# A change to a kernel

A Trainium2 kernel in raw Bass. Each change is traced through the code before it is run; then its result is given, and at the end why.

## The inputs

From the reference program:

~~~python
D_MODEL = 1024
BATCH = 1
SEQ = 256
DEPTH = 2
GRID_W = 64
CTX_LEN = 256
HEAD_DIM = 64
BLOCK = 128
MLP_GROUPS = 4
MLP_WIDTH = MLP_GROUPS * HEAD_DIM
WIN_HEADS = 4
WIN_KV = 2
WINDOW = 128
GLB_HEADS = 4
GLB_KV = 2
RET_HEADS = 4
RET_VDIM = HEAD_DIM
N_BRANCH = 4
BRANCH_W = 256
ROPE_BASE = 10000.0
D_FF = 2816
N_EXPERTS = 8
TOP_K = 2
D_FF_EXPERT = 1792
N_DENSE = (DEPTH + 1) // 2
N_MOE = DEPTH // 2
EPS = 1e-6
NEG_INF = -1e30
IN_SPLITS = (2 * MLP_WIDTH,
             WIN_HEADS * HEAD_DIM, WIN_KV * HEAD_DIM, WIN_KV * HEAD_DIM,
             GLB_HEADS * HEAD_DIM, GLB_KV * HEAD_DIM, GLB_KV * HEAD_DIM,
             RET_HEADS * HEAD_DIM, RET_HEADS * HEAD_DIM, RET_HEADS * RET_VDIM, RET_HEADS * RET_VDIM,
             N_BRANCH * D_MODEL)
IN_WIDTH = sum(IN_SPLITS)
kernel_name = 'hybrid_parallel_mixer_dit'
~~~

The reference program's inputs, by name, type and shape:

~~~text
x: float32 [1, 256, 1024]
c: float32 [1, 1024]
ctx: float32 [1, 256, 1024]
c_ctx: float32 [1024]
w_mod: float32 [2, 1024, 6144]
b_mod: float32 [2, 6144]
g_norm1: float32 [2, 1024]
g_norm2: float32 [2, 1024]
w_in: float32 [2, 1024, 6656]
mlp_g_v: float32 [2, 4, 64]
mlp_w_s: float32 [2, 4, 128, 128]
mlp_b_s: float32 [2, 4, 128]
win_q_norm: float32 [2, 64]
win_k_norm: float32 [2, 64]
win_sink: float32 [2, 4]
glb_q_norm: float32 [2, 64]
glb_k_norm: float32 [2, 64]
ret_decay: float32 [2, 2, 4]
ret_gn: float32 [2, 4, 64]
w_branch: float32 [2, 4, 256, 1024]
w_out: float32 [2, 1024, 1024]
ffn_w1: float32 [1, 1024, 2816]
ffn_w3: float32 [1, 1024, 2816]
ffn_w2: float32 [1, 2816, 1024]
router_w: float32 [1, 1024, 8]
router_b: float32 [1, 8]
moe_w1: float32 [1, 8, 1024, 1792]
moe_w3: float32 [1, 8, 1024, 1792]
moe_w2: float32 [1, 8, 1792, 1024]
~~~

## The kernel

This version passes the check below. Parts that the changes do not touch are left out, as marked.

~~~python
from contextlib import ExitStack
import numpy as np
import concourse.bass as bass
from concourse import mybir
F32 = mybir.dt.float32
F32R = mybir.dt.float32r
ALU = mybir.AluOpType
ACT = mybir.ActivationFunctionType
AX_X = mybir.AxisListType.X
P = 128
D = 1024
KC = D // P
SEQ = 256
CTX = 256
TOK = SEQ + CTX
NBLK = TOK // P
LBLK = SEQ // P
HD = 64
NH = 4
DEPTH = 2
MIX_W = 2560
COL_U, COL_V = 0, 256
COL_WQ, COL_WK, COL_WV = 512, 768, 896
COL_GQ, COL_GK, COL_GV = 1024, 1280, 1408
COL_RQ, COL_RK, COL_RV, COL_RG = 1536, 1792, 2048, 2304
OUT_COLS = (COL_U, COL_WQ, COL_GQ, COL_RQ)
# ... lines 27 to 29 left out
NEXP = 8
EPS = 1e-6
SCALE = HD ** -0.5
BIG = 1e30
UNIT = 2048
UC = UNIT // KC
MIX_UNITS = MIX_W // UC
GROUPS = D // UC
GROUP_UNITS = NBR + 1
OUT_UNITS = D // UC
# ... lines 40 to 45 left out
FFN_PARTS = (12, 10)
EXP_CHUNKS = DFE // P
EXP_UNITS = EXP_CHUNKS + KC
# ... lines 49 to 51 left out
HALF = UNIT // 2
UPPER_FIRST = (1, 0)
RING = 3
assert GU % RING == 0 and UNIT == 2 * D
UNITS0 = MIX_UNITS + GROUPS * GROUP_UNITS + OUT_UNITS + sum(FFN_PARTS) + 2 * KC
SH1, SC1, G1, SH2, SC2, G2 = range(6)
# ... lines 58 to 63 stand in the diff
    return sum(2 * len(attention_items(x)) for x in range(layer)) + mixer * len(attention_items(layer))
def heads_before(layer, m):
    return layer * 20 + 6 * m
def build_program(nc, t):
    with ExitStack() as ctx:
# ... lines 69 to 72 left out
        def at(name, shape, dt, offset):
            return nc.alloc_sbuf_tensor_at(name, shape, dt, offset=offset)
# ... lines 75 to 80 left out
        def sem(name):
            return ctx.enter_context(nc.semaphore(name))
# ... lines 83 to 85 left out
        xT = sb("xT", [P, KC, TOK])
        hhi = sb("hhi", [P, KC, TOK], F32R)
        hlo = sb("hlo", [P, KC, TOK], F32R)
        region = place["at"]
        mix = sb("mix", [P, NBLK, MIX_W])
        headsT = sb("headsT", [HD, 8, TOK])
        acchi = at("acchi", [P, KC, TOK], F32R, region)
        acclo = at("acclo", [P, KC, TOK], F32R, region + 4 * KC * TOK)
        hidhi = at("hidhi", [P, 12 * TOK], F32R, region)
        hidlo = at("hidlo", [P, 12 * TOK], F32R, region + 4 * 12 * TOK)
        modring = at("modring", [P, MOD_RING, KC, UC], F32, region)
        gates = at("gates", [P, NBR, 2, TOK], F32, region + 4 * NBLK * MIX_W)
        region2 = place["at"]
        brhi = sb("brhi", [P, KC, TOK], F32R)
# ... lines 100 to 105 stand in the diff
        expT = at("expT", [P, 2, TOK], F32, region2 + 4 * 4096)
        kdec = at("kdec", [P, 2, NBLK, NH * HD], F32, region2 + 4 * 5120)
        wsrow = at("wsrow", [P, NH, P], F32, region2 + 4 * 7168)
        wsT = at("wsT", [P, NH, P], F32, region2 + 4 * 7680)
# ... lines 110 to 136 left out
        before = at("before", [P, 2, P], F32, region2 + 4 * 6464)
# ... lines 138 to 146 left out
        tmp = sb("tmp", [P, 2, TOK])
        stateB = at("stateB", [HD, 3, NH * HD], F32, place["at"] - 4 * 2 * TOK)
        decay = sb("decay", [P, DEPTH, NH, P])
        ident = sb("ident", [P, P])
        ones = sb("ones", [P, P])
# ... lines 152 to 158 left out
        mod = sb("mod", [P, DEPTH, 6, KC, 2])
        gsc = sb("gsc", [P, DEPTH, 2, KC, 2])
        wmask = sb("wmask", [P, 2, P])
        axial = sb("axial", [P, 2, LBLK, 32])
        rot = sb("rot", [P, 2, NBLK, 32])
        qkw = sb("qkw", [P, DEPTH, 4, HD])
        gv = sb("gv", [P, DEPTH, NH * HD])
# ... lines 166 to 169 left out
        stat = sb("stat", [P, 3, 24])
# ... lines 171 to 173 left out
        psA = ctx.enter_context(nc.psum_tensor("psA", [P, 4, 512], F32))
        psB = ctx.enter_context(nc.psum_tensor("psB", [P, 4, 512], F32))
# ... lines 176 to 189 left out
        setup_copied = sem("setup_copied")
# ... lines 191 to 196 left out
        x_placed = sem("x_placed")
# ... lines 198 to 200 left out
        w_used = sem("w_used")
        dve_step = sem("dve_step")
        act_step = sem("act_step")
        out_stored = sem("out_stored")
        out_placed = sem("out_placed")
# ... lines 206 to 211 stand in the diff
        h_ready = sem("h_ready")
        h_split = sem("h_split")
        L = range(DEPTH)
        mix_taken = [sem(f"mix_taken{l}") for l in L]
        ws_turned = sem("ws_turned")
        ws_copied = sem("ws_copied")
        v_normed = sem("v_normed")
# ... lines 219 to 222 left out
        head_placed = sem("head_placed")
# ... lines 224 to 246 left out
        out_taken = [sem(f"out_taken{l}") for l in L]
# ... lines 248 to 250 left out
        down_taken = [sem(f"down_taken{k}") for k in range(3)]
# ... lines 252 to 290 left out
        first_mix = [0, UNITS0]
        first_group = [u + MIX_UNITS for u in first_mix]
        first_out = [u + GROUPS * GROUP_UNITS for u in first_group]
        first_ffn = [u + OUT_UNITS for u in first_out]
        first_part = [first_ffn[0], first_ffn[0] + FFN_PARTS[0] + KC]
        first_exp = first_ffn[1]
        ROOTS = 6
        NORM1, ROOT_V, ROOT_W, ROOT_G, ROOT_GN, NORM2 = range(ROOTS)
# ... lines 299 to 337 left out
            def square(n, slot, w, col, at_zero=False):
                dst = raw[:, slot].rearrange("p (c n) -> p c n", c=KC)
                src = w.rearrange("(c p) n -> p c n", p=P)
                half = KC // 2
                unit_loads(n, slot, (dst[:, half:KC], src[:, half:KC, ds(col, UC)]), (dst[:, 0:half], src[:, 0:half, ds(col, UC)]),
                           at_zero)
# ... lines 344 to 444 left out
        def _(pe):
            def mm(out, lhsT, rhs, start=True, stop=True):
                return nc.tensor.matmul(out, lhsT, rhs, start=start, stop=stop)
            def mm3(out, a, b, start, stop):
                mm(out, a[0], b[0], start, False)
                mm(out, a[0], b[1], False, False)
                return mm(out, a[1], b[0], False, stop)
            def w(slot, col, n):
                return whi[:, slot, col:col + n], wlo[:, slot, col:col + n]
            def h(k, a, b):
                return hhi[:, k, a:b], hlo[:, k, a:b]
# ... lines 456 to 458 left out
            nc.tensor.transpose(psB[:, 0, P:P + 24], rows2[:], ident[0:24, 0:24]).then_inc(setup_turned, 1)
            for c in range(KC):
                if c >= 4:
                    pe.wait_ge(x_placed, c - 3)
# ... lines 463 to 479 left out
            for g in range(EARLY_GROUPS):
                if g >= 2:
                    pe.wait_ge(mod_copied, g - 1)
                for x in range(2):
                    u = 2 * g + x
                    pe.wait_ge(mod_landed[u % MOD_RING], 16 * (u // MOD_RING + 1))
                    mod_multiply(psB[0:2, 2 + g % 2, x * UC:(x + 1) * UC], modring[:, u % MOD_RING]).then_inc(mod_used, 1)
# ... lines 487 to 500 stand in the diff
                for j in range(2):
                    for k in range(KC):
                        last = mm3(psA[:, 2 * pair + j, 0:T], w(slot, k * UC + j * P, P), b(k), k == 0, k == KC - 1)
                return last
            def turn_heads(l, m, heads, col):
                pe.wait_ge(heads_ready, 3 * l + m + 1)
                for j in range(heads):
                    if j >= 4:
                        pe.wait_ge(head_placed, heads_before(l, m) + j - 3)
                    for b in range(NBLK):
                        last = nc.tensor.transpose(psA[0:HD, j % 4, b * P:(b + 1) * P],
                                                   mix[:, b, col + j * HD:col + (j + 1) * HD], ident[:])
                    last.then_inc(head_turned, 1)
                pe.wait_ge(head_placed, heads_before(l, m) + heads)
            def mod_half(l, x):
                n = l * MOD_GROUPS + EARLY_GROUPS + x // 4
# ... lines 517 to 522 left out
            def attention(l, m, vcol):
# ... lines 524 to 526 left out
                for step in range(n + 2):
                    if step < n:
# ... lines 529 to 532 left out
                        mm(psB[:, i % 2, 0:nk], headsT[:, hd, b * P:(b + 1) * P],
                           headsT[:, NH + hd // 2, k0:k0 + nk]).then_inc(scores_ready, 1)
# ... lines 535 to 562 left out
            def retention(l):
# ... lines 564 to 580 left out
                for b in range(blocks_of(l)):
# ... lines 582 to 589 left out
                    for d, state in enumerate((stateF, stateB)):
                        if before[b][d] is not None:
                            for hd in range(NH):
                                last = mm(psB[:, b % 2, d * 256 + hd * HD:d * 256 + (hd + 1) * HD],
# ... lines 594 to 610 stand in the diff
                        arrived(i * 2 + (at_unit + (chunks + s)))
                        pe.wait_ge(down_taken[k], i * 2 + (down_done + s + 1))
                        for c in range(chunks):
# ... lines 614 to 637 stand in the diff
                    last = nc.tensor.transpose(psB[:, 0, g * P:(g + 1) * P], wsrow[:, g, :], ident[:])
                last.then_inc(ws_turned, 1)
                pe.wait_ge(ws_copied, l + 1)
                pe.wait_ge(v_normed, l + 1)
                for g in range(NH):
                    last = mm(psB[:, 1 + g // 2, (g % 2) * 256:(g % 2 + 1) * 256], wsT[:, g, :],
                              mix[:, :, COL_V + g * HD:COL_V + (g + 1) * HD])
                last.then_inc(mlp_mixed, 1)
                turn_heads(l, 0, 6, COL_WQ)
                pe.wait_ge(mlp_done, l + 1)
                attention(l, 0, COL_WV)
                turn_heads(l, 1, 6, COL_GQ)
                attention(l, 1, COL_GV)
                turn_heads(l, 2, 8, COL_RQ)
                retention(l)
                pe.wait_ge(branches_ready, l + 1)
                for c in range(KC):
                    if c >= 4:
                        pe.wait_ge(br_lo[l], c - 3)
                    col = OUT_COLS[c // 2] + (c % 2) * P
# ... lines 658 to 661 left out
                with pe.Fori(0, GROUPS // 2) as i:
                    for j in range(2 * GROUP_UNITS):
# ... lines 664 to 668 left out
                        else:
                            for c in range(2):
                                for br in range(NBR):
                                    pe.wait_ge(proj_taken[l], i * (4 * NBR) + ((2 * g + c) * NBR + br + 1))
                                    for k in (2 * br, 2 * br + 1):
                                        last = mm3(psB[:, br, 0:T], w(j % 2, k * UC + c * P, P),
                                                   (brhi[:, k, 0:T], brlo[:, k, 0:T]), k == 2 * br, k == 2 * br + 1)
                                    if (c, br) != (1, NBR - 1):
                                        last.then_inc(proj_ready[l], 1)
# ... lines 678 to 688 stand in the diff
                        if k:
# ... lines 690 to 695 stand in the diff
                            for half, part in enumerate((hhi, hlo)):
                                last = mm(psB[:, 1, b * NEXP:(b + 1) * NEXP], part[:, k, b * P:(b + 1) * P].bitcast(F32),
# ... lines 698 to 707 left out
                    pe.wait_ge(out_taken[l], OUT_UNITS + 2)
# ... lines 709 to 714 left out
                    pe.wait_ge(tok_lo, 2 * LBLK)
# ... lines 716 to 725 left out
                    def gather(half, n):
# ... lines 727 to 730 left out
                        part = (tokhi, toklo)[half]
# ... lines 732 to 847 left out
        def _(act):
            step = Steps(act, act_step)
            def f(out, in_, func, **k):
                return nc.scalar.activation(out, in_, func, **k)
            def hi_part(n, slot):
                for h in UPPER_FIRST:
                    act.wait_ge(raw_landed[slot][h], 8 * n + (16 - 8 * slot))
                    part = slice(h * HALF, (h + 1) * HALF)
                    f(whi[:, slot, part], raw[:, slot, part], ACT.Copy).then_inc(hi_ready, 1)
            def next_hi(n, slot):
                act.wait_ge(w_used, n + 1)
                hi_part(n + 2, slot)
            for l in range(DEPTH):
                act.sem_inc(mix_taken[l], 2)
                act.sem_inc(gates_taken[l], 2)
            act.wait_ge(setup_copied, 1)
# ... lines 864 to 866 left out
            f(lgx[:, 1, :], lgx[:, 1, :], ACT.Ln, bias=1.0).then_inc(lg_steps, 1)
# ... lines 868 to 871 left out
            for l in range(DEPTH):
                for hd in range(NH):
# ... lines 874 to 876 left out
                    for d in range(2):
                        col = (l * 2 + d) * NH + hd
                        last = f(tmp[:, n % 2, d * P:(d + 1) * P], rel[:, d, :], ACT.Exp, scale=lgx[:, 2, col:col + 1])
                    last.then_inc(decay_exp, 1)
# ... lines 881 to 898 stand in the diff
                    act.wait_ge(head_turned, heads_before(l, m) + j + 1)
                    f(headsT[:, j, :], psA[0:HD, j % 4, :], ACT.Copy).then_inc(head_placed, 1)
            def attention(l, m):
                items = attention_items(l)
                n = len(items)
                for t_ in range(n + 1):
                    if t_ < n:
# ... lines 906 to 914 left out
                    if t_ >= 1:
# ... lines 916 to 920 left out
                        f(expT[:, i % 2, 0:nk], psA[:, i % 2, 0:nk], ACT.Copy).then_inc(probs_placed, 1)
            def feed_forward(k, chunks, T, at_unit, up_done):
                with act.Fori(0, chunks // 2) as i:
                    for s in range(2):
# ... lines 925 to 941 stand in the diff
                    hi_part(1, 1)
                for u in range(MIX_UNITS):
# ... lines 944 to 950 stand in the diff
                place_heads(l, 0, 6)
                attention(l, 0)
                root(l * ROOTS + ROOT_G, stat[:, 0, 0:NBLK * 6])
                place_heads(l, 1, 6)
                attention(l, 1)
                place_heads(l, 2, 8)
                root(l * ROOTS + ROOT_GN, stat[:, 0, 0:T // P * NH])
                for c in range(KC):
                    act.wait_ge(br_turned[l], c + 1)
                    f(brhi[:, c, 0:T], psA[:, c % 4, 0:T], ACT.Copy).then_inc(br_hi[l], 1)
                with act.Fori(0, GROUPS // 2) as i:
                    for j in range(2 * GROUP_UNITS):
                        g, u = divmod(j, GROUP_UNITS)
                        next_hi(i * (2 * GROUP_UNITS) + (first_group[l] + j), j % 2)
                        if u == 0:
# ... lines 966 to 980 stand in the diff
                    act.dma_start(rb[:], t["router_b"].broadcast_to([P, NEXP])).then_inc(router_landed, 16)
                    act.dma_start(eidx[:], t["k_eidx"]).then_inc(router_landed, 16)
# ... lines 983 to 987 left out
                    f(stat[:, 0, 4:6], stat[:, 0, 2:4], ACT.Exp).then_inc(gap_exp, 1)
                    for n in range(2 * LBLK):
                        act.wait_ge(tok_turned, n + 1)
                        f(tokhi[:, n // 2, (n % 2) * 512:(n % 2 + 1) * 512], psA[:, n, :], ACT.Copy).then_inc(tok_hi, 1)
                    act.wait_ge(most_ready, 1)
                    fullest = act.value_load(most_i[0:1, 0:1], min_val=0, max_val=SEQ)
                    def ehi_part(e, u):
                        s_ = u % RING
                        for h in UPPER_FIRST:
                            act.wait_ge(eraw_landed[s_][h], e * (16 * GU // RING) + 16 * (u // RING + 1))
                            part = slice(h * HALF, (h + 1) * HALF)
                            f(ehi[:, s_, part], eraw[:, s_, part], ACT.Copy).then_inc(ehi_ready, 1)
                    def place_up(e, i):
                        act.wait_ge(eup_turned, e * UPS + (i + 1))
                        f(eupT_hi[:, 2 * i:2 * i + 2, :].rearrange("p c n -> p (c n)"), psA[:, 2, 0:2 * P], ACT.Copy).then_inc(eupT_hi_ready, 1)
                    def place_gathered(half, n):
                        act.wait_ge(gathered, n * 2 + (half + 1))
                        f((ghi, glo)[half][:].rearrange("p c n -> p (c n)"), psB[:, 0:2, :].rearrange("p a n -> p (a n)"),
                          ACT.Copy).then_inc(gathered_placed, 1)
                    def gathered_expert(e):
                        first = isinstance(e, int) and e == 0
                        final = isinstance(e, int) and e == NEXP - 1
# ... lines 1010 to 1051 left out
        def _(dve):
            step = Steps(dve, dve_step)
            V = nc.vector
            def tt(out, a, b, op):
                return V.tensor_tensor(out, a, b, op)
# ... lines 1057 to 1061 left out
            def split(hi, lo, x):
                step(V.tensor_copy(hi, x))
                return tt(lo, x, hi.bitcast(F32), ALU.subtract)
# ... lines 1065 to 1085 left out
            for n in range(DEPTH * NH):
# ... lines 1087 to 1090 left out
                tt(decay[:, l, hd, :], tmp[:, n % 2, 0:P], tmp[:, n % 2, P:2 * P], ALU.add).then_inc(decay_used, 1)
# ... lines 1092 to 1095 left out
            dve.wait_ge(setup_copied, 1)
            modcols = mod[:].rearrange("p l s c w -> p (l s c) w")
            def copy_rows(n, where, bank):
                V.tensor_copy(modrows[where][:, n % 2 if isinstance(n, int) else 0, :], bank).then_inc(mod_copied, 1)
            def add_bias(n, bank):
                dve.wait_ge(mod_turned, n + 1)
                part = slice(4 * n, 4 * n + 4) if isinstance(n, int) else ds(n * 4, 4)
                tt(modcols[:, part, :], bank[:, 0:8].rearrange("p (n w) -> p n w", w=2),
                   vecT[:, part].unsqueeze(2).broadcast_to([P, 4, 2]), ALU.add).then_inc(mod_added, 1)
            def scales(l, second):
                dve.wait_ge(mod_added, l * MOD_GROUPS + (MOD_GROUPS if second else EARLY_GROUPS))
# ... lines 1107 to 1116 left out
            add_bias(EARLY_GROUPS - 1, psB[:, 1])
            scales(0, 0)
# ... lines 1119 to 1133 stand in the diff
                if a.shape[1] == heads and nb * heads != heads:
                    return a.unsqueeze(1).unsqueeze(3).broadcast_to([P, nb, heads, n])
                return a.rearrange("p (b h) -> p b h", b=nb).unsqueeze(3).broadcast_to([P, nb, heads, n])
            def rms(col, heads, root):
                x, n = heads_view(col, heads), NBLK * heads
                sq = scrA[:, 0:n * HD].rearrange("p (b h d) -> p b h d", b=NBLK, d=HD)
                step(tt(sq, x, x, ALU.mult))
                step(V.tensor_reduce(stat[:, 0, 0:n], scrA[:, 0:n * HD].rearrange("p (n d) -> p n d", d=HD), AX_X, ALU.add))
                V.tensor_scalar(stat[:, 0, 0:n], stat[:, 0, 0:n], 1.0 / HD, EPS, ALU.mult, ALU.add).then_inc(ms_ready, 1)
                dve.wait_ge(root_ready, root + 1)
                step(V.reciprocal(stat[:, 0, 0:n], stat[:, 0, 0:n]))
                step(tt(x, x, per_head(stat[:, 0, 0:n], NBLK, heads), ALU.mult))
            def rope(col, heads, table, nb):
                x = mix[:, 0:nb, col:col + heads * HD].rearrange("p b (h t d) -> p b h t d", t=2, d=HD // 2)
                x1, x2 = x[:, :, :, 0, :], x[:, :, :, 1, :]
                cos, sin = (table[:, k, 0:nb, :].unsqueeze(2).broadcast_to([P, nb, heads, HD // 2]) for k in range(2))
                n = nb * heads * HD // 2
                a, b = (s[:, 0:n].rearrange("p (b h d) -> p b h d", b=nb, h=heads) for s in (scrA, scrB))
                tt(a, x1, sin, ALU.mult)
                step(tt(b, x2, sin, ALU.mult))
                tt(x1, x1, cos, ALU.mult)
                step(tt(x2, x2, cos, ALU.mult))
                tt(x1, x1, b, ALU.subtract)
                return tt(x2, x2, a, ALU.add)
            def attention_heads(l, m, col, root):
                rms(col, 6, l * ROOTS + root)
                for k, (c, heads) in enumerate(((col, NH), (col + NH * HD, 2))):
                    x = heads_view(c, heads)
                    wt = qkw[:, l, 2 * m + k, :].unsqueeze(1).unsqueeze(1).broadcast_to([P, NBLK, heads, HD])
                    last = tt(x, x, wt, ALU.mult)
                step(last)
                rope(col, 6, axial, LBLK).then_inc(heads_ready, 1)
            def attention(l, m):
                items = attention_items(l)
                n = len(items)
                per = HALVES // (2 * n)
                groups = l * MOD_GROUPS + EARLY_GROUPS + m * HALVES // 8
                for t_ in range(n + 2):
# ... lines 1172 to 1185 left out
                    if t_ >= 2:
# ... lines 1187 to 1192 left out
                        col = OUT_COLS[m + 1] + hd * HD
# ... lines 1194 to 1203 left out
            def retention(l):
                nb = blocks_of(l)
# ... lines 1206 to 1248 left out
                sq = scrA[:, 0:n * HD].rearrange("p (b h d) -> p b h d", b=nb, d=HD)
# ... lines 1250 to 1272 left out
            def ups(k, chunks, T, at_unit, up_done, turns_done):
                with dve.Fori(0, chunks // 2) as i:
                    step.loop(turns_done + i, 2 * UP_STEPS)
                    for s in range(2):
# ... lines 1277 to 1280 left out
                        split(hidhi[:, ds(i * (2 * T) + s * T, T)], hidlo[:, ds(i * (2 * T) + s * T, T)], x).then_inc(up_taken[k], 1)
            for l in range(DEPTH):
                T = blocks_of(l) * P
# ... lines 1284 to 1287 left out
                with dve.Fori(0, MIX_UNITS // 2) as i:
                    for s in range(2):
                        next_lo(i * 2 + (first_mix[l] + s), s)
                dve.wait_ge(mix_taken[l], MIX_UNITS + 2)
                dve.wait_ge(ws_turned, l + 1)
                V.tensor_copy(wsT[:].rearrange("p g n -> p (g n)"), psB[:, 0, :]).then_inc(ws_copied, 1)
                rms(COL_V, NH, l * ROOTS + ROOT_V)
                v = mix[:, :, COL_V:COL_V + NH * HD]
                tt(v, v, gv[:, l, :].unsqueeze(1).broadcast_to([P, NBLK, NH * HD]), ALU.mult).then_inc(v_normed, 1)
                attention_heads(l, 0, COL_WQ, ROOT_W)
                dve.wait_ge(mlp_mixed, l + 1)
                for g in range(NH):
                    u = mix[:, :, COL_U + g * HD:COL_U + (g + 1) * HD]
                    mixed = psB[:, 1 + g // 2, (g % 2) * 256:(g % 2 + 1) * 256].rearrange("p (b d) -> p b d", d=HD)
                    last = V.scalar_tensor_tensor(out=u, in0=mixed, scalar=rowsT[:, 16 + l * NH + g:17 + l * NH + g], in1=u,
                                                  op0=ALU.add, op1=ALU.mult)
                last.then_inc(mlp_done, 1)
                attention(l, 0)
                attention_heads(l, 1, COL_GQ, ROOT_G)
                attention(l, 1)
                scales(l, 1)
                dve.wait_ge(attn_done, items_before(l, 1) + len(attention_items(l)))
                step(rope(COL_RQ, NH, rot, NBLK))
                rope(COL_RK, NH, rot, NBLK).then_inc(heads_ready, 1)
                dve.wait_ge(heads_ready, 3 * l + 3)
                retention(l)
                for c in range(KC):
                    dve.wait_ge(br_hi[l], c + 1)
                    tt(brlo[:, c, 0:T], psA[:, c % 4, 0:T], brhi[:, c, 0:T].bitcast(F32), ALU.subtract).then_inc(br_lo[l], 1)
# ... lines 1317 to 1319 left out
                with dve.Fori(0, GROUPS // 2) as i:
                    step.loop(i, STEPS)
                    for j in range(2 * GROUP_UNITS):
# ... lines 1323 to 1327 left out
                        for c in range(2):
                            for br in range(NBR):
                                if (c, br) == (1, NBR - 1):
                                    dve.wait_ge(w_used, n + 1)
# ... lines 1332 to 1342 left out
                            hi, lo = (a[:, ds(oc, 1), 0:T].rearrange("p o n -> p (o n)") for a in (acchi, acclo))
# ... lines 1344 to 1509 left out
                        def down_pair(i, more):
                            step.n, step.base = start, e * per + (i * 2 + EXP_CHUNKS * UP_STEPS)
                            for s in range(2):
                                n = i * 2 + (at_unit + (EXP_CHUNKS + s))
                                if more:
                                    next_lo(n, s)
                                dve.wait_ge(w_used, n + 1)
                                x = tmp[:, s, SEQ:2 * SEQ]
                                c = combB[:, ds(e, 1), :].rearrange("p o n -> p (o n)")
                                m = moe[:, ds(i * 2 + s, 1), :].rearrange("p o n -> p (o n)")
                                step(tt(x, psA[:, 2 * s, 0:T], c, ALU.mult))
                                tt(m, m, x, ALU.add).then_inc(down_taken[2], 1)
# ... lines 1522 to 1571 left out
~~~

## The check

Each version is built for the chip and then run in the instruction-level simulator with its race detector on. The run must end, and the outputs must be finite and agree with the reference within bounds. A version can fail by a data race, a semaphore race, a deadlock, NaN or inf, wrong values, a read of memory that it has not written, or a refusal by the build. The simulator fills memory that was never written with NaN and refuses most reads of bytes that still belong to an earlier tile.

## Change 1, to the kernel above

~~~diff
--- before.py
+++ after.py
@@ -58,6 +58,10 @@
 ds = bass.ds
 def blocks_of(layer):
     return NBLK if layer < DEPTH - 1 else LBLK
+def mix_blocks(layer, unit):
+    first = unit * UC
+    keys_values = (COL_WK, COL_GK, COL_RK, COL_RV)
+    return NBLK if layer < DEPTH - 1 or any(first <= c < first + UC for c in keys_values) else LBLK
 def attention_items(layer):
     return [(h, b, 0, TOK) if b < LBLK else (h, b, SEQ, CTX) for b in range(blocks_of(layer)) for h in range(NH)]
 def items_before(layer, mixer):
@@ -100,6 +104,7 @@
         brlo = sb("brlo", [P, KC, TOK], F32R)
         xrows = at("xrows", [P, NBLK, D], F32, region2)
         hf = at("hf", [P, KC, TOK], F32, region2)
+        sqr = at("sqr", [P, 2, TOK], F32, region2 + 4 * 5120)
         scrA = at("scrA", [P, 1536], F32, region2)
         scrB = at("scrB", [P, 1536], F32, region2 + 4 * 1536)
         expS = at("expS", [P, 2, TOK], F32, region2 + 4 * 3072)
@@ -206,6 +211,8 @@
         out_turned = sem("out_turned")
         squares = sem("squares")
         meansq = sem("meansq")
+        spread_ready = sem("spread_ready")
+        rinv_spread = sem("rinv_spread")
         ms_ready = sem("ms_ready")
         root_ready = sem("root_ready")
         xn_ready = sem("xn_ready")
@@ -487,14 +494,19 @@
                 if g:
                     turn_rows(g - 1, 0, psB[:, 1])
             turn_rows(EARLY_GROUPS - 1, 0, psB[:, 1])
+            def mean_square(k, c, slot, T, first, final):
+                pe.wait_ge(squares, k * KC + (c + 1))
+                for b in range(T // P):
+                    last = mm(psB[:, 0, b:b + 1], sqr[:, slot, b * P:(b + 1) * P], ones[:, 0:1],
+                              first and b == 0, final and b == T // P - 1)
+                last.then_inc(meansq, 1)
             def norm(k, T):
-                pe.wait_ge(squares, k * KC + KC)
-                if k == 0:
-                    pe.wait_ge(setup_copied, 1)
-                for c in range(KC):
-                    last = mm(psB[:, 0, 0:T], ones[:], hf[:, c, 0:T], c == 0, c == KC - 1)
-                last.then_inc(meansq, 1)
-                pe.wait_ge(h_split, k * KC + KC)
+                pe.wait_ge(spread_ready, k + 1)
+                for b in range(T // P):
+                    last = mm(psB[:, 1, b * P:(b + 1) * P], ones[:], tmp[:, 1, b * P:(b + 1) * P])
+                last.then_inc(rinv_spread, 1)
+            def h_arrived(k, c):
+                pe.wait_ge(h_split, k * KC + c + 1)
             def arrived(n):
                 pe.wait_ge(lo_ready, n * 2 + 2)
             def two_chunks(slot, pair, b, T):
@@ -594,17 +606,24 @@
                                           headsT[:, hd, b * P:(b + 1) * P], state[:, before[b][d], hd * HD:(hd + 1) * HD])
                     last.then_inc(ret_ready[l], 1)
             def feed_forward(k, chunks, T, at_unit, up_done, down_done, beside=False):
-                with pe.Fori(0, chunks // 2) as i:
+                def up_pair(i, first):
                     for s in range(2):
                         if s == 0:
                             pe.wait_ge(down_taken[k], down_done + 2)
                         arrived(i * 2 + (at_unit + s))
                         pe.wait_ge(up_taken[k], i * 2 + (up_done + s + 1))
-                        for j in range(2):
-                            for c in range(KC):
-                                last = mm3(psA[:, 2 * s + j, 0:T], w(s, (j * KC + c) * P, P), h(c, 0, T), c == 0, c == KC - 1)
+                        by_chunk = first and s == 0
+                        for j, c in [(j, c) for c in range(KC) for j in range(2)] if by_chunk else \
+                                    [(j, c) for j in range(2) for c in range(KC)]:
+                            if by_chunk and j == 0:
+                                h_arrived(1, c)
+                            last = mm3(psA[:, 2 * s + j, 0:T], w(s, (j * KC + c) * P, P), h(c, 0, T), c == 0, c == KC - 1)
                         last.then_inc(w_used, 1)
-                with pe.Fori(0, KC // 2) as i:
+                if k == 0:
+                    up_pair(0, True)
+                with pe.Fori(1 if k == 0 else 0, chunks // 2) as i:
+                    up_pair(i, False)
+                def down_pair(i, first):
                     for s in range(2):
                         if s == 0:
                             pe.wait_ge(up_taken[k], up_done + (chunks + 2))
@@ -614,24 +633,35 @@
                             last = mm3(psA[:, 2 * s, 0:T], w(s, c * P, P),
                                        (hidhi[:, c * T:(c + 1) * T], hidlo[:, c * T:(c + 1) * T]), c == 0, c == chunks - 1)
                         last.then_inc(w_used, 1)
+                        if k == 1 and not (first and s == 0):
+                            mean_square(2, i * 2 + (s - 1), 1 - s, TOK, first, False)
                         if beside and s == 0:
                             for x in range(2):
                                 pe.wait_ge(modf_landed[x], i * 16 + 16)
                                 mod_multiply(psB[0:2, 2, x * UC:(x + 1) * UC], modfull[:, x]).then_inc(modf_used, 1)
                         elif beside:
                             turn_rows(i + MOD_GROUPS, 2, psB[:, 1])
+                if k == 1:
+                    down_pair(0, True)
+                with pe.Fori(1 if k == 1 else 0, KC // 2) as i:
+                    down_pair(i, False)
             for l in range(DEPTH):
                 T = blocks_of(l) * P
+                for c in range(KC) if l == 0 else (KC - 1,):
+                    mean_square(2 * l, c, c % 2, TOK, c == 0, c == KC - 1)
                 norm(2 * l, TOK)
-                with pe.Fori(0, MIX_UNITS // 2) as i:
-                    for s in range(2):
-                        arrived(i * 2 + (first_mix[l] + s))
-                        pe.wait_ge(mix_taken[l], i * 2 + (s + 1))
-                        for b in range(NBLK):
-                            for k in range(KC):
-                                last = mm3(psA[:, 2 * s + b // 2, (b % 2) * UC:(b % 2 + 1) * UC],
-                                           h(k, b * P, (b + 1) * P), w(s, k * UC, UC), k == 0, k == KC - 1)
-                        last.then_inc(w_used, 1)
+                for u in range(MIX_UNITS):
+                    s, blocks = u % 2, mix_blocks(l, u)
+                    arrived(first_mix[l] + u)
+                    pe.wait_ge(mix_taken[l], u + 1)
+                    order = [(b, k) for k in range(KC) for b in range(blocks)] if u == 0 else \
+                            [(b, k) for b in range(blocks) for k in range(KC)]
+                    for b, k in order:
+                        if (u, b) == (0, 0):
+                            h_arrived(2 * l, k)
+                        last = mm3(psA[:, 2 * s + b // 2, (b % 2) * UC:(b % 2 + 1) * UC], h(k, b * P, (b + 1) * P), w(s, k * UC, UC),
+                                   k == 0 and (u != 0 or b % 2 == 0), k == KC - 1 and (u != 0 or b % 2 == 1))
+                    last.then_inc(w_used, 1)
                 pe.wait_ge(mix_taken[l], MIX_UNITS + 2)
                 pe.wait_ge(late_landed, 16 * (l + 1))
                 for g in range(NH):
@@ -678,11 +708,12 @@
                         last.then_inc(w_used, 1)
                 pe.wait_ge(gates_taken[l], GROUPS * NBR + 2)
                 pe.wait_ge(acc_ready[l], KC)
-                with pe.Fori(0, OUT_UNITS // 2) as i:
-                    for s in range(2):
-                        arrived(i * 2 + (first_out[l] + s))
-                        pe.wait_ge(out_taken[l], i * 2 + (s + 1))
-                        two_chunks(s, s, lambda k: (acchi[:, k, 0:T], acclo[:, k, 0:T]), T).then_inc(w_used, 1)
+                for u in range(OUT_UNITS):
+                    arrived(first_out[l] + u)
+                    pe.wait_ge(out_taken[l], u + 1)
+                    two_chunks(u % 2, u % 2, lambda k: (acchi[:, k, 0:T], acclo[:, k, 0:T]), T).then_inc(w_used, 1)
+                    for c in range(max(2 * u - 2, 0), 2 * u if u < OUT_UNITS - 1 else KC):
+                        mean_square(2 * l + 1, c, c % 2, T, c == 0, c == KC - 1)
                 norm(2 * l + 1, T)
                 if l == 0:
                     for k, chunks in enumerate(FFN_PARTS):
@@ -690,6 +721,7 @@
                             pe.wait_ge(down_taken[k - 1], KC + 2)
                         feed_forward(k, chunks, T, first_part[k], 0, 0, k == 0)
                 else:
+                    h_arrived(3, KC - 1)
                     pe.wait_ge(router_landed, 16 * 7)
                     for b in range(LBLK):
                         for k in range(KC):
@@ -881,18 +913,24 @@
             def root(k, ap):
                 act.wait_ge(ms_ready, k + 1)
                 f(ap, ap, ACT.Sqrt).then_inc(root_ready, 1)
+            def square(k, c, slot, T, free):
+                if not free:
+                    act.wait_ge(meansq, k * KC + (c - 1))
+                x = xT[:, c, 0:T] if isinstance(c, int) else xT[:, ds(c, 1), 0:T].rearrange("p o n -> p (o n)")
+                f(sqr[:, slot, 0:T], x, ACT.Square).then_inc(squares, 1)
             def norm(k, T):
-                for c in range(KC):
-                    last = f(hf[:, c, 0:T], xT[:, c, 0:T], ACT.Square)
-                    last.then_inc(squares, 1)
                 l, second = divmod(k, 2)
-                root(l * ROOTS + (NORM2 if second else NORM1), tmp[:, 0, 0:T])
+                root(l * ROOTS + (NORM2 if second else NORM1), stat[:, 0, 0:T // P])
                 sh = SH2 if second else SH1
                 for c in range(KC):
                     act.wait_ge(xn_ready, k * KC + c + 1)
                     for w in range(T // SEQ):
-                        part = hf[:, c, w * SEQ:(w + 1) * SEQ]
-                        last = f(part, part, ACT.Identity, scale=gsc[:, l, second, c, w:w + 1], bias=mod[:, l, sh, c, w:w + 1])
+                        part, shift = slice(w * SEQ, (w + 1) * SEQ), mod[:, l, sh, c, w:w + 1]
+                        if k == 2 * DEPTH - 1:
+                            step(f(hf[:, c, part], hf[:, c, part], ACT.Identity, bias=shift))
+                            last = f(hhi[:, c, part], hf[:, c, part], ACT.Copy)
+                        else:
+                            last = f(hhi[:, c, part], hf[:, c, part], ACT.Identity, bias=shift)
                     last.then_inc(h_ready, 1)
             def place_heads(l, m, heads):
                 for j in range(heads):
@@ -925,17 +963,24 @@
                         next_hi(i * 2 + (at_unit + s), s)
                         act.wait_ge(up_taken[k], i * 2 + (up_done + (s + 1)))
                         f(tmp[:, s, 0:T], psA[:, 2 * s, 0:T], ACT.Silu).then_inc(up_silu[k], 1)
-            def down_his(chunks, at_unit, turns):
-                with act.Fori(0, turns) as i:
+            def down_his(chunks, at_unit, turns, square_x=False):
+                def pair(i, square_x, first):
                     for s in range(2):
                         next_hi(i * 2 + (at_unit + (chunks + s)), s)
+                        if square_x:
+                            act.wait_ge(down_taken[1], i * 2 + (s + 3))
+                            square(2, i * 2 + s, s, TOK, first)
+                if square_x:
+                    pair(0, True, True)
+                with act.Fori(1 if square_x else 0, turns) as i:
+                    pair(i, square_x, False)
             for l in range(DEPTH):
                 T = blocks_of(l) * P
                 if l == 0:
-                    act.wait_ge(x_placed, KC)
+                    for c in range(KC):
+                        act.wait_ge(x_placed, c + 1)
+                        square(0, c, c % 2, TOK, c < 2)
                     act.wait_ge(mod_ready, 1)
-                else:
-                    act.wait_ge(down_taken[1], KC + 2)
                 norm(2 * l, TOK)
                 if l == 0:
                     hi_part(0, 0)
@@ -944,7 +989,8 @@
                     s = u % 2
                     next_hi(first_mix[l] + u, s)
                     func = ACT.Gelu_apprx_tanh if u < 2 else ACT.Silu if u * UC == COL_RG else ACT.Copy
-                    f(mix[:, :, u * UC:(u + 1) * UC], psA[:, 2 * s:2 * s + 2, :].rearrange("p a (b n) -> p (a b) n", n=UC),
+                    n = mix_blocks(l, u)
+                    f(mix[:, 0:n, u * UC:(u + 1) * UC], psA[:, 2 * s:2 * s + n // 2, :].rearrange("p a (b n) -> p (a b) n", n=UC),
                       func).then_inc(mix_taken[l], 1)
                 root(l * ROOTS + ROOT_V, stat[:, 0, 0:NBLK * NH])
                 root(l * ROOTS + ROOT_W, stat[:, 0, 0:NBLK * 6])
@@ -966,15 +1012,17 @@
                             act.wait_ge(gates_used[l], i * 2 + (g + 1))
                         if u < NBR:
                             f(gates[:, u, :, 0:T], psA[:, 2 * (u % 2):2 * (u % 2) + 2, 0:T], ACT.Sigmoid).then_inc(gates_taken[l], 1)
-                with act.Fori(0, OUT_UNITS // 2 - l) as i:
-                    for s in range(2):
-                        next_hi(i * 2 + (first_out[l] + s), s)
-                act.wait_ge(out_taken[l], OUT_UNITS + 2)
+                for u in range(OUT_UNITS):
+                    if l == 0 or u < OUT_UNITS - 2:
+                        next_hi(first_out[l] + u, u % 2)
+                    act.wait_ge(out_taken[l], u + 3)
+                    for c in (2 * u, 2 * u + 1):
+                        square(2 * l + 1, c, c % 2, T, u == 0)
                 norm(2 * l + 1, T)
                 if l == 0:
                     for k, chunks in enumerate(FFN_PARTS):
                         feed_forward(k, chunks, T, first_part[k], 0)
-                        down_his(chunks, first_part[k], KC // 2)
+                        down_his(chunks, first_part[k], KC // 2, k == 1)
                 else:
                     act.wait_ge(h_split, 3 * KC + KC)
                     act.dma_start(rw[:], t["router_w"][0].rearrange("(c p) e -> p c e", p=P)).then_inc(router_landed, 16)
@@ -1119,15 +1167,39 @@
             dve.sem_inc(mod_ready, 1)
             def norm(k, T):
                 l, second = divmod(k, 2)
-                dve.wait_ge(meansq, k + 1)
-                V.tensor_scalar(tmp[:, 0, 0:T], psB[:, 0, 0:T], EPS, None, ALU.add).then_inc(ms_ready, 1)
+                nb = T // P
+                rinv = stat[:, 0, 0:nb]
+                dve.wait_ge(meansq, k * KC + KC)
+                V.tensor_scalar(rinv, psB[:, 0, 0:nb], EPS, None, ALU.add).then_inc(ms_ready, 1)
                 dve.wait_ge(root_ready, l * ROOTS + (NORM2 if second else NORM1) + 1)
-                step(V.reciprocal(tmp[:, 0, 0:T], tmp[:, 0, 0:T]))
-                for c in range(KC):
-                    tt(hf[:, c, 0:T], xT[:, c, 0:T], tmp[:, 0, 0:T], ALU.mult).then_inc(xn_ready, 1)
-                for c in range(KC):
+                step(V.reciprocal(rinv, rinv))
+                for b in range(nb):
+                    last = V.tensor_scalar(tmp[:, 1, b * P:(b + 1) * P], ident[:], stat[:, 0, b:b + 1], float(D), ALU.mult, ALU.mult)
+                last.then_inc(spread_ready, 1)
+                dve.wait_ge(rinv_spread, k + 1)
+                def scaled(c):
+                    for w in range(T // SEQ):
+                        part = slice(w * SEQ, (w + 1) * SEQ)
+                        last = V.scalar_tensor_tensor(out=hf[:, c, part], in0=xT[:, c, part], scalar=gsc[:, l, second, c, w:w + 1],
+                                                      in1=psB[:, 1, part], op0=ALU.mult, op1=ALU.mult)
+                    last.then_inc(xn_ready, 1)
+                def low(c):
                     dve.wait_ge(h_ready, k * KC + c + 1)
-                    split(hhi[:, c, 0:T], hlo[:, c, 0:T], hf[:, c, 0:T]).then_inc(h_split, 1)
+                    for w in range(T // SEQ):
+                        part = slice(w * SEQ, (w + 1) * SEQ)
+                        hi = hhi[:, c, part].bitcast(F32)
+                        if k == 2 * DEPTH - 1:
+                            last = tt(hlo[:, c, part], hf[:, c, part], hi, ALU.subtract)
+                        else:
+                            last = V.scalar_tensor_tensor(out=hlo[:, c, part], in0=hf[:, c, part],
+                                                          scalar=mod[:, l, SH2 if second else SH1, c, w:w + 1], in1=hi,
+                                                          op0=ALU.add, op1=ALU.subtract)
+                    last.then_inc(h_split, 1)
+                for c in range(KC + 2):
+                    if c < KC:
+                        scaled(c)
+                    if c >= 2:
+                        low(c - 2)
             def heads_view(col, heads, nb=NBLK):
                 return mix[:, 0:nb, col:col + heads * HD].rearrange("p b (h d) -> p b h d", d=HD)
             def per_head(a, nb, heads, n=HD):
~~~

### Trace

**Step 1. Hunks in order.**
- `mix_blocks`: block count per mixing unit, so layer 1 may compute 2 of 4.
- `sqr`: [P,2,TOK] F32 at region2 words 5120..6143.
- Semaphores `spread_ready` and `rinv_spread`.
- PE: `mean_square` accumulates psB bank 0, one column per block. `norm` spreads 1/rms into psB bank 1 from `tmp[:,1]`. `h_arrived` waits on `h_split`. The `setup_copied` wait is removed.
- PE `feed_forward`: peeled first pairs, chunk-outer order in the first up unit, mean squares between down units.
- PE mixing and output loops unrolled, with interleaved flags in unit 0; output units carry mean squares.
- ACT: `square`, new `norm`, squares in down and output loops, `mix_blocks` in the evacuation.
- DVE: `norm` rewritten, with scale and shift partly moved there.

**Step 2. Arithmetic of the norm.** The old code took `ones` × squares and only added EPS, so `ones` holds 1/D. The new sum over partitions of `sqr[p, token]*ones[p,0]` gives each token's mean in column b. Then `ident * stat * float(D)` is a diagonal of 1024·rinv, and `ones` times that gives rinv of token n on every partition. `hf = x*gsc*rinv`; ACT adds the shift with `bias=shift` into `hhi`; DVE forms `(hf + shift) - hi`. For k=3 ACT writes the shifted value into `hf` and DVE subtracts `hi` alone. The values agree.

**Step 3. Flags in bank 0.** c=0, b=0 has start; b=1..3 have none. The Trainium skill's PSUM page says start clears bits over the bank and a later matmul overwrites where the bit is clear. So b=1..3 overwrite at c=0 and add from c=1. In the down phase, (i=0,s=1) gives c=0 slot 0 with `first` True; (1,0) gives c=1 slot 1; (1,1) gives c=2 slot 0; (3,1) gives c=6. The layer-1 prologue does c=7, slot 1, final. All eight appear once. No other printed start hits bank 0 meanwhile: the `beside` work is in k=0, banks 1 and 2.

**Step 4. Mixing unit 0.** Blocks 0,1 share bank 0 and blocks 2,3 share bank 1. At k=0, b=0 starts, then b=1 arrives without start and its columns are clear, so it overwrites. Later k add. `h_arrived` comes at b=0 of every k. Other units keep block-outer order with start per block; b=1's start clears the bits of b=0, which is already complete. In the first up unit, j=0 and j=1 lie in different banks and each starts at c=0. The flags hold.

**Step 5. Removed wait on `setup_copied`.** Does PE overwrite psB bank 0 (`psB[:, 0, P:P + 24]`) before it is copied? PE waits `squares >= 1`; ACT issues its first square after its own `act.wait_ge(setup_copied, 1)`. The chain closes this.

**Step 6. Counts in norm 0.** ACT squares c=0,1 freely, c=2 waits meansq 1, c=7 waits 6. PE waits squares 1..8. PE reaches these after the early modulation groups, which wait on `mod_copied` (DVE) and DMA, not on ACT's later work. DVE waits meansq 8. No cycle.

**Step 7. Output phase, OUT_UNITS = 4.** PE: u=0 none, u=1 c 0,1; u=2 c 2,3; u=3 c 4..7. ACT u=0 waits `out_taken` 3 and squares 0,1. At u=1 c=2 needs meansq base+1 and c=3 base+2, both made by PE at u=1. At u=2 c=4,5 need 3,4, made at PE u=2 from squares 3,4. At u=3 c=6,7 need 5,6, made at PE u=3 from ACT's u=2. PE's `w_used` comes before its mean squares, and ACT's `next_hi` before its `out_taken` wait, so DVE's split is never held behind a square that needs it. Layer 1 skips the last two `next_hi`, as `OUT_UNITS // 2 - l` did. The DVE lines that increment `out_taken` are left out; the total 4+2 fits one per unit.

**Step 8. Down phase.** ACT waits `down_taken[1] >= i*2+s+3`: 3 at first, 10 at last, equal to KC+2. c=2 waits meansq 17, the count after c=0 on the same slot; c=7 waits 22, after c=5. PE after unit c waits the square of c-1, which needs only `down_taken` for c-1 and older mean squares. It proceeds.

**Step 9. `sqr` overlap.** `xrows` and `hf` end at word 4096, and `expT` spans 4096..5119. `kdec` (5120..7167) and `brlo` chunks 2,3 overlap `sqr`. PE's reads of those precede the output matmuls whose `out_taken` ACT awaits. In FFN part 1 the retention is long over. Tensors placed by the left-out lines 110 to 136 cannot be checked.

**Step 10. `tmp`, `stat`, psB bank 1.** `tmp[:,1]` was last used by decay, silu or DVE products, all finished before `meansq` completes. PE reads it after `spread_ready`; DVE waits `rinv_spread`. The reciprocal is wrapped in `step` before `stat` serves as a pointer scalar, which answers the Vector page's stale-scalar warning. Bank 1 is read in `scaled` only; PE next writes it after all of that norm's h chunks have arrived. `scalar_tensor_tensor` has one PSUM tensor input, xT and the pointer being SBUF. `low` has two SBUF tensors starting at partition 0. All legal.

**Step 11. `hf`, `hhi`, `hlo`.** DVE's `low(c-2)` waits `h_ready`, which follows `xn_ready` for that chunk, so its own write of `hf` is complete. In k=3 the in-place ACT write goes through `step` before the Copy reads it. PE's full read waits: mixing unit 0 covers all k; the first up unit covers all c; layer 1 has `h_arrived(3, KC - 1)` before the router.

**Step 12. Skipped blocks in layer 1.** Units 3, 5, 7, 8 get 4 blocks (WK/WV, GK/GV, RK, RV); 0, 1, 2, 4, 6, 9 get 2. DVE's `rms`, v scaling and ropes still read blocks 2,3 of v and q. Are those words unwritten or NaN? `mix` blocks 2,3 are region words 5120..10239. `hidhi` (0..6143) and `hidlo` (6144..12287) cover them, and part 0 with 12 chunks of 512 wrote them all in layer 0. They are finite, and the rms adds EPS. The outcome: v mixing keeps b as separate columns; attention queries are b < LBLK; retention outputs use two blocks; u blocks 2,3 lie outside T=256. The stale values reach no output. Evacuation of n=2 reads one bank, and the shapes match.

**Step 13. Remaining.** The `step` count in DVE's norm falls from nine to one per call; `Steps` is left out, but its use is relative (`start`, `step.loop`). Hidden waits on `meansq` cannot be seen.

**Step 14. Weighing.** No printed line yields a fault. The riskiest new access is ACT's write of `sqr` over `kdec`/`brlo` bytes, closed by `act.wait_ge(out_taken[l], u + 3)`. The next is the stale read of mix blocks 2,3, closed by the full writes of `hidhi`/`hidlo`. The leftover risk is the hidden region2 placement. The forecast is a pass.

Verdict before the run: it passes the check (chance of passing: 80 in 100).

### Result

The version read memory that it had not written, or went out of bounds.

~~~text
RuntimeError: Attempt to read data for sbuf tensor mix_55 (id: 13) accessed memory that's potentially conflicting with
  - hidhi_59 (line 78, 
~~~

## Trying a fix

The message reports a read of `mix_55` (id 13) on bytes last owned by `hidhi_59`; line 78 stands in the `hidhi` entry, and the rest is cut. `hidhi` covers region words 0 to 6143, while block 2 of `mix` starts at 5120. In layer 1, `mix_blocks` makes units 0, 1, 2, 4, 6 and 9 evacuate only blocks 0 and 1. `rms(COL_V, NH, ...)` still reads all `NBLK` blocks, its block 2 at words 5376 to 5631. Step 12 accepted such reads as finite, but ownership decides. The V matmul, `mlp_done` loop, `attention_heads`, `turn_heads` and `rope(COL_RQ, ...)` repeat the slip. Every skipped slice needs a write through `mix` before these readers. One fill on the Vector engine serves them all and any left-out reader, and keeps the shortened matmuls.

~~~diff
--- before.py
+++ after.py
@@ -1362,4 +1362,9 @@
                         next_lo(i * 2 + (first_mix[l] + s), s)
                 dve.wait_ge(mix_taken[l], MIX_UNITS + 2)
+                skipped = [x for x in range(MIX_UNITS) if mix_blocks(l, x) < NBLK]
+                for x in skipped:
+                    last = V.memset(mix[:, mix_blocks(l, x):NBLK, x * UC:(x + 1) * UC], 0.0)
+                if skipped:
+                    step(last)
                 dve.wait_ge(ws_turned, l + 1)
                 V.tensor_copy(wsT[:].rearrange("p g n -> p (g n)"), psB[:, 0, :]).then_inc(ws_copied, 1)
~~~

The six fills cover exactly the slices ACT skips, after the hidden tensors' last matmuls. `step` orders them before `rms`; PE reads wait for `v_normed`, `mlp_done` or `heads_ready`, all later on DVE. Zero rows stay finite through `EPS` and reach no output. No tensor is added. The extra step likely fits `Steps`, whose body is left out. Other risks are a hidden reader ahead of the fill and a later fault in layer 1, which has not run to its end. Chance of passing: 80 in 100.

The patched version passed the check.

The run confirms that writing the skipped slices through `mix` removes the refused reads, and that the extra `step` fits; it was not run on a chip. The patch cures the fault, but the readers still work over blocks that no output uses, and the fills are new Vector work. "Every skipped slice needs a write" is too strong: cutting the reads to the layer's blocks also suffices. "Any left-out reader" is a guess at left-out lines.

## Why change 1 failed

The rule comes from the check: most reads under another name of bytes that still belong to an overlapping tensor are refused, whatever finite value they hold. Before the change, the evacuation `f(mix[:, :, ...])` wrote all four blocks in both layers, so each later read through `mix` found bytes written through `mix`.

On a chip the old words would probably do no harm. Block 2 and 3 results stay in their own columns, layer 1's attention queries take only blocks 0 and 1, and the patched version passes with zeros in the skipped slices.

The trace in hindsight. Step 12 went wrong. It listed the unwritten blocks, the reads of them by "`rms`, v scaling and ropes", and the `hidhi`/`hidlo` overlap, then closed with "They are finite" and "The stale values reach no output". That answers wrong values and NaN, but not the check's separate refusal of bytes that still belong to another tensor.

The printed code showed it beforehand: `at("hidhi", ..., region)`, the new `mix[:, 0:n, ...]`, and the unchanged `n = heads_view(col, heads), NBLK * heads` and `v = mix[:, :, ...]`. Step 14 repeated the error by calling the `hidhi`/`hidlo` writes the closure of the stale read, and its "No printed line yields a fault" was false for the same reason. Step 12's "ropes" was also too wide: the attention ropes run over `LBLK`, and only the `COL_RQ` rope reads query blocks 2 and 3. Step 12's block counts and offsets were right, and the semaphore counts of steps 6, 7 and 8 recount correctly.

To carry over. When a change narrows what is written to a tensor that shares bytes with another, check that every later read is narrowed equally or that the skipped bytes are written first. Most reads of finite leftovers from the overlapping tensor, even if their results are discarded, still fail this check.
